# A change to a kernel

A Trainium2 kernel in Tile for eight cores. Each change is traced through the code before it is run; then its result is given, and at the end why.

## The inputs

From the reference program:

~~~python
D_MODEL = 1024
BATCH = 1
SEQ = 256
DEPTH = 2
GLA_HEADS = 4
GLA_KEY = D_MODEL // 2
GLA_VAL = D_MODEL
GLA_DK = GLA_KEY // GLA_HEADS
GLA_DV = GLA_VAL // GLA_HEADS
GLA_GATE_RANK = 16
GLA_TAU = 16.0
GLA_CHUNK = 64
GLA_SPLITS = (GLA_KEY, GLA_KEY, GLA_VAL, GLA_VAL, GLA_GATE_RANK)
GLA_COLS = 2 * GLA_KEY + 2 * GLA_VAL + GLA_GATE_RANK
RWKV_DIM = D_MODEL // 2
RWKV_HEAD = 64
RWKV_HEADS = RWKV_DIM // RWKV_HEAD
RWKV_DECAY_RANK = 64
RWKV_A_RANK = 64
RWKV_G_RANK = 128
RWKV_SPLITS = (RWKV_DIM, RWKV_DECAY_RANK, RWKV_DIM, RWKV_DIM, RWKV_A_RANK, RWKV_G_RANK)
RWKV_COLS = 3 * RWKV_DIM + RWKV_DECAY_RANK + RWKV_A_RANK + RWKV_G_RANK
RWKV_LN_EPS = 64e-5
N_IN = GLA_COLS + RWKV_COLS + 2 * D_MODEL
FFN_DIM = ((8 * D_MODEL // 3 + 255) // 256) * 256
N_EXPERTS = 8
MOE_TOP_K = 2
MOE_FFN = 7 * D_MODEL // 2
N_DENSE = (DEPTH + 1) // 2
N_MOE = DEPTH // 2
NORM_EPS = 1e-6
kernel_name = 'hybrid_gla_rwkv7_moe_adaln'
~~~

The reference program's inputs, by name, type and shape, before any split over the cores:

~~~text
x: bfloat16 [1, 256, 1024]
c: bfloat16 [1, 1024]
w_ada: bfloat16 [2, 1024, 6144]
b_ada: bfloat16 [2, 6144]
ln1_g: bfloat16 [2, 1024]
ln2_g: bfloat16 [2, 1024]
w_in: bfloat16 [2, 1024, 6928]
gla_alpha_up: bfloat16 [2, 16, 512]
gla_alpha_b: bfloat16 [2, 512]
gla_norm_g: bfloat16 [2, 1024]
gla_w_o: bfloat16 [2, 1024, 1024]
rwkv_mu: bfloat16 [2, 1792]
rwkv_w0: bfloat16 [2, 512]
rwkv_w2: bfloat16 [2, 64, 512]
rwkv_a0: bfloat16 [2, 512]
rwkv_a2: bfloat16 [2, 64, 512]
rwkv_g2: bfloat16 [2, 128, 512]
rwkv_k_k: bfloat16 [2, 512]
rwkv_k_a: bfloat16 [2, 512]
rwkv_r_k: bfloat16 [2, 8, 64]
rwkv_lnx_g: bfloat16 [2, 512]
rwkv_lnx_b: bfloat16 [2, 512]
rwkv_w_o: bfloat16 [2, 512, 1024]
w_out: bfloat16 [2, 1024, 1024]
ffn_w1: bfloat16 [1, 1024, 2816]
ffn_w3: bfloat16 [1, 1024, 2816]
ffn_w2: bfloat16 [1, 2816, 1024]
moe_router: bfloat16 [1, 1024, 8]
moe_w1: bfloat16 [1, 8, 1024, 3584]
moe_w3: bfloat16 [1, 8, 1024, 3584]
moe_w2: bfloat16 [1, 8, 3584, 1024]
lnf_g: bfloat16 [1024]
~~~

## The kernel

This version passes the check below. Parts that the changes do not touch are left out, as marked.

~~~python
import math
from concourse import mybir, bass
from concourse.masks import make_identity
from concourse.kernels.custom_comms import mesh
A = mybir.AluOpType
F = mybir.ActivationFunctionType
BF = mybir.dt.bfloat16
F32 = mybir.dt.float32
HF = mybir.dt.float16
X = mybir.AxisListType.X
G8 = [list(range(8))]
ALL = ("core_a", "core_b", "hbm")
KAP = 0.5 * math.exp(-0.5)
NM = 10
H0 = 16
# ... lines 16 to 30 left out
def kernel(tc, ins, outs):
    nc = tc.nc
    V, S, P, D, Q = nc.vector, nc.scalar, nc.gpsimd, nc.sync, nc.tensor
# ... lines 34 to 38 left out
    cst = tc.sbuf_pool(name="cst", bufs=1)
# ... lines 40 to 42 left out
    with cst as cst, wts as wts, act as act, psp as psp:
        cnt = [0]
        def ps(tag="ps"):
# ... lines 46 to 52 stand in the diff
            for lim, tag, b in cls:
                if n <= lim:
                    return act.tile(shape, dt, name=f"{name}_{cnt[0]}", tag=tag, bufs=b)
        def gt(shape, dt, name):
            return at(shape, dt, name, cls=GCLS)
        with tc.manual_schedule(engines={mybir.EngineType.Activation, mybir.EngineType.PE}):
            ident = cst.tile([128, 128], BF, name="ident")
            make_identity(nc, ident[:])
            mhalf = cst.tile([128, 2], F32, name="mhalf")
            V.memset(mhalf[:], -0.5)
            ones_f = cst.tile([128, 64], F32, name="ones_f")
            V.memset(ones_f[:], 1.0)
            identf = cst.tile([128, 128], F32, name="identf")
            V.tensor_copy(identf[:], ident[:])
            ones_b = cst.tile([128, 128], BF, name="ones_b")
            V.memset(ones_b[:], 1.0)
            k8 = cst.tile([8, 128], BF, name="k8")
            V.memset(k8[:], 1.0 / 1024.0)
            c64 = cst.tile([64, 64], BF, name="c64")
# ... lines 72 to 103 left out
            ones8 = cst.tile([8, 128], F32, name="ones8")
            V.memset(ones8[:], 1.0 / 256.0)
            oh = cst.tile([8, 1], F32, name="oh")
            V.tensor_copy(oh[:], prb[:, bass.ds(vpid, 1)])
            V.tensor_scalar(out=sel8[:], in0=ones8[:], scalar1=oh[:, 0:1], scalar2=None, op0=A.mult)
            def after(x, y, sync=True):
                c = mybir.DependencyClass.Sync if sync else mybir.DependencyClass.NoSync
                tc.add_manual_dep(x.ins, y.ins.name, mybir.DependencyInfo(c, mybir.DependencyReason.DATA), reason="order")
            xtok = act.tile([128, 2, 128], BF, name="xtok")
            vrs = [cst.tile([128, 128], BF, name=f"vr{i}") for i in range(3)]
# ... lines 114 to 118 left out
            def vload(g, name, src, n, w=128, c0=0, new=True, eng=None):
                if new:
                    row[name] = (g, nrow[g])
                    nrow[g] += n
                r = row[name][1]
# ... lines 124 to 129 stand in the diff
            vload(0, "ln1", ins["ln1_g"][:, :], 2, eng=S)
            MU = [("rk", [(0, True, 64), (576, True, 64)]), ("vw", [(1088, True, 64), (512, False, 64)]), ("ad", [(1600, False, 64)]),
                  ("gd", [(1664, False, 128)])]
            for nm, parts in MU:
                c0 = 0
                for i, (o, dyn, w) in enumerate(parts):
                    sl = bass.ds(ppid * 64 + o, w) if dyn else slice(o, o + w)
                    vload(1, "mu" + nm, ins["rwkv_mu"][:, sl], 2, w, c0, i == 0)
# ... lines 138 to 155 stand in the diff
                    i = D.dma_start(out=dst, in_=src)
                    if issued:
                        after(i, issued[-1], False)
# ... lines 159 to 165 stand in the diff
            ada_r = {}
            def ada_q(ss):
                def mk(s_):
                    def f():
                        if wada[0] is None:
                            wada[0] = wts.tile([128, 8, 2, 128], BF, name="wada0", tag="moe", bufs=NM)
                        return wada[0][:, :, s_, :], ins["w_ada"][0].rearrange("(k p) c -> p k c", p=128)[:, :, bass.ds(spid * 128 + s_ * 1024, 128)]
                    return f
                queue.extend(mk(s_) for s_ in ss)
            def ada_block_q(l, i, base, n):
                def mk(h):
                    def f():
                        if (l, i) not in ada_r:
                            ada_r[l, i] = wts.tile([128, 8, 128 * n], BF, name=f"wadr{l}{i}", tag="moe", bufs=NM)
                        return ada_r[l, i][:, 4 * h:4 * h + 4, :], ins["w_ada"][l].rearrange("(k p) c -> p k c", p=128)[:, 4 * h:4 * h + 4, bass.ds(spid * 128 * (4 if l == 0 else 6) + base, 128 * n)]
                    return f
                queue.extend([mk(0), mk(1)])
            def small_q():
                queue.append(lambda: (vrs[2][0:6, :], ins["b_ada"][1].rearrange("(s c) -> s c", s=6)[:, bass.ds(spid * 128, 128)]))
                queue.append(lambda: (vrs[2][6:7, :], ins["lnf_g"][:].unsqueeze(0)))
# ... lines 186 to 192 left out
            WB = ("ga", "gb", "pg", "vg", "kg", "q")
# ... lines 194 to 204 left out
            LW = {"w2": ([64, 64], lambda l: ins["rwkv_w2"][l]), "a2": ([64, 64], lambda l: ins["rwkv_a2"][l]),
# ... lines 206 to 209 left out
            def lw_q(l, names):
                def mk(nm):
                    def f():
                        shp, src = LW[nm]
                        lw[l][nm] = wts.tile(shp, BF, name=f"{nm}{l}", tag=nm, bufs=2)
# ... lines 215 to 219 left out
            def ffn_q():
                def one(nm):
                    def f(h):
                        def g():
                            if nm not in fw:
                                fw[nm] = wts.tile([128, 8, 352], BF, name="f" + nm, tag="moe", bufs=NM)
# ... lines 226 to 237 left out
            def moe_src(n, fc, i):
                k0, kn = i * 8 // MSUB, 8 // MSUB
                if n == "w2":
                    src = ins["moe_w2"][0, 0][fc * 512:(fc + 1) * 512, :].rearrange("(f p) c -> p f c", p=128)
# ... lines 242 to 246 left out
            def moe_q(fc):
                def mk(n, i):
                    def f():
                        if (n, fc) not in mw:
                            mw[n, fc] = moe_tile(n, fc)
                        sl, src = moe_src(n, fc, i)
                        return mw[n, fc][:, sl, :], src
# ... lines 254 to 258 left out
            lw_q(0, ("w2", "a2", "g2", "aup"))
            win_q(0, WA[4:])
            FREE = len(queue)
            win_q(0, WB)
            ada_block_q(0, 0, 2048, 4)
            small_q()
            lw_q(0, ("wo", "rwo", "wout"))
# ... lines 266 to 271 stand in the diff
            ada_block_q(1, 1, 384, 3)
            lw_q(1, ("wo", "rwo", "wout"))
            N2 = len(queue) - FREE - N0 - N1
# ... lines 275 to 277 left out
            pump(FREE)
            tabs = []
            def columns(g):
                n = nrow[g]
                pv = ps()
                Q.matmul(pv[:, 0:n], lhsT=vrs[g][:n, :], rhs=ident[:n, :n], start=True, stop=True)
                vec = cst.tile([128, n], F32, name=f"vec{g}")
                V.tensor_copy(vec[:], pv[:, 0:n])
                hlf = cst.tile([128, n], F32, name=f"hlf{g}")
                V.tensor_scalar(out=hlf[:], in0=vec[:], scalar1=0.5, scalar2=None, op0=A.mult)
                t = {"vec": vec, "hlf": hlf}
                if g == 1:
                    t["omv"] = cst.tile([128, n], F32, name="omv")
                    V.tensor_scalar(out=t["omv"][:], in0=vec[:], scalar1=-1.0, scalar2=1.0, op0=A.mult, op1=A.add)
# ... lines 292 to 294 left out
            def vc(name, l=0, n=128, t="vec", a=0):
                g, r = row[name]
                return tabs[g][t][a:n, r + l:r + l + 1]
# ... lines 298 to 302 left out
            V.scalar_tensor_tensor(out=cact[:], in0=cth[:], scalar=1.0, in1=tabs[0]["hlf"][:, 0:8], op0=A.add, op1=A.mult)
# ... lines 304 to 310 left out
            def adaln_rest(l):
# ... lines 312 to 317 left out
                mo = cst.tile([128, nb], F32, name=f"mo{l}")
                V.tensor_copy(mo[:], pm[:, 0:nb])
                moA = cst.tile([128, 8, nb], F32, name=f"moA{l}")
                allgather(moA[:], mo[:], "R p f -> S p R f")
                g, r = row[f"bada{l}"]
                mv = moA[:].rearrange("p r s -> p (r s)").rearrange("p (s b) -> p s b", b=8)[:, :, bass.ds(vpid, 1)].rearrange("p s o -> p (s o)")
                V.tensor_tensor(out=mod[:, l, s0:6], in0=mv, in1=tabs[g]["vec"][:, r + s0:r + 6], op=A.add)
            gp = cst.tile([128, 4], F32, name="gp")
            gh = cst.tile([128, 4], F32, name="gh")
            def gains(l, i):
                s_, nm = ((1, "ln1"), (4, "ln2"))[i]
                V.scalar_tensor_tensor(out=gp[:, 2 * l + i:2 * l + i + 1], in0=mod[:, l, s_:s_ + 1], scalar=1.0, in1=vc(nm, l), op0=A.add, op1=A.mult)
# ... lines 330 to 332 left out
            for t in range(2):
                Q.matmul(pxt[:, t * 128:(t + 1) * 128], lhsT=xtok[:, t, :], rhs=ident[:], start=True, stop=True)
# ... lines 335 to 346 stand in the diff
                V.tensor_copy(ss[:], p1[0:1, 0:256])
                ss8 = at([8, 256], BF, "ss8", 2)
# ... lines 349 to 354 stand in the diff
                S.activation(out=rs[:], in_=lg[:], func=F.Exp, scale=-0.5)
                return rs
            hT = [act.tile([128, 8, 272], HF, name="hT")] * 2
            for h in hT[:1]:
                V.memset(h[:, :, H0 - 1:H0], 0.0)
            def normed(l, which, dt=BF):
# ... lines 361 to 363 left out
                P.tensor_scalar(out=xg[:], in0=xT_cur[0][:], scalar1=gp[:, i:i + 1], scalar2=None, op0=A.mult)
                xs = at([128, 256], F32, "xs", 2)
                V.tensor_tensor(out=xs[:], in0=xg[:], in1=rs[:], op=A.mult)
                hm = at([128, 256], HF, "hm", 2)
                sh = mod[:, l, 3 * which:3 * which + 1]
# ... lines 369 to 374 stand in the diff
            def chunks(t):
                return t.rearrange("p (c t) -> p c t", t=64)
            def mixer(l):
                w, d = win[l], lw[l]
                _, hm, _ = normed(l, 0)
                h = hT[0]
                allgather(h[:, :, H0:H0 + 256], hm[:], "R p f -> S p R f")
                S.preload_act_table_set(EXP_SET)
                if l == 0:
                    columns(1)
                    for i in range(2):
                        V.tensor_scalar(out=rkb[i][:], in0=ones_b[:64, :64], scalar1=vc("r_k", i, 64), scalar2=None, op0=A.mult)
                def proj(c0, M):
                    p = ps()
                    first = None
                    for k in range(8):
# ... lines 391 to 402 stand in the diff
                    return t
                def shifted(o, p, t, nm, a, b):
                    V.scalar_tensor_tensor(out=o, in0=p[a:b, 0:256], scalar=vc("mu" + nm, l, b, "vec", a), in1=t[a:b, :], op0=A.mult, op1=A.add)
                p_rk, first = proj(0, 128)
                if l == 0:
                    pump(N0 + len(WA), first)
                else:
                    pump(NMX, first)
                t = shift_tmp(p_rk, "rk", 128)
                kT = at([64, 256], F32, "kT")
                shifted(kT[:], p_rk, t, "rk", 64, 128)
                sqk = at([64, 256], BF, "sqk")
                S.activation(out=sqk[:], in_=kT[:], func=F.Square, scale=vc("k_k", l, 64))
                rT = at([64, 256], F32, "rT")
                p_vw, _ = proj(128, 128)
                t2 = shift_tmp(p_vw, "vw", 128)
                vw = at([128, 256], HF, "vw")
                shifted(vw[:], p_vw, t2, "vw", 0, 128)
                vb = vw[0:64, :]
                twd = at([64, 256], HF, "twd")
                S.activation(out=twd[:], in_=vw[64:128, :], func=F.Tanh)
                p_ad, _ = proj(384, 80)
                t3 = shift_tmp(p_ad, "ad", 64)
                pss = ps()
                for j in range(2):
                    Q.matmul(pss[:, j:j + 1], lhsT=sqk[:, ts(j)], rhs=ones_b[:64, 0:1], start=True, stop=True)
                ssm = at([128, 2], F32, "ssm")
                V.tensor_scalar(out=ssm[:], in0=pss[:, 0:2], scalar1=1e-24, scalar2=None, op0=A.max)
                inv = at([128, 2], F32, "inv")
                P.tensor_tensor(out=inv[:], in0=ssm[:], in1=mhalf[:], op=A.pow)
                dgi = at([128, 2, 128], F32, "dgi")
# ... lines 434 to 436 left out
                S.activation(out=thw[:], in_=pz[:64, 0:256], func=F.Tanh, scale=0.5, bias=vc("w0", l, 64, "hlf"))
                d1 = at([64, 256], F32, "d1")
# ... lines 439 to 464 stand in the diff
                def seg(ap):
                    return ap.rearrange("p (j c) t -> p j c t", j=2)
                def arv(a_):
# ... lines 468 to 476 stand in the diff
                P.tensor_scalar(out=kf[:], in0=tha[:], scalar1=vc("k_a", l, 64, "hlf"), scalar2=vc("k_a", l, 64, "omh"), op0=A.mult, op1=A.add)
# ... lines 478 to 487 stand in the diff
                for j in range(2):
                    Q.matmul(pA[:, 256 + j * 128:384 + j * 128], lhsT=AR[:, j, 0, :], rhs=bh[:, ts(j)], start=True, stop=True)
                Y = at([128, 2, 128], HF, "Y")
# ... lines 491 to 501 stand in the diff
                S.activation(out=tga[:], in_=p_gab[:, 0:256], func=F.Tanh, scale=0.5)
                tgb = gt([128, 256], F32, "tgb")
# ... lines 504 to 528 stand in the diff
                    V.scalar_tensor_tensor(out=sil[:], in0=thp[:], scalar=1.0, in1=p_g[:, 0:256], op0=A.add, op1=A.mult)
                    lz = gt([128, 256], F32, "lz")
                    S.activation(out=lz[:], in_=ez[:], func=F.Ln, bias=1.0)
                    la = gt([128, 256], F32, "la")
                    P.tensor_tensor(out=la[:], in0=mnz[:], in1=lz[:], op=A.subtract)
                    bc = gt([128, 256], F32, "bc")
                    V.tensor_tensor_scan(out=bc[:], data0=smask[:], data1=la[:], initial=0.0, op0=A.mult, op1=A.add)
                    G["bc"] = bc
                def g2():
                    eb = gt([128, 256], F32, "eb")
                    S.activation(out=eb[:], in_=G["bc"][:], func=F.Exp, scale=1.0 / 16.0)
                    ieb = gt([128, 256], F32, "ieb")
                    S.activation(out=ieb[:], in_=G["bc"][:], func=F.Exp, scale=-1.0 / 16.0)
                    ke = gt([128, 256], BF, "ke")
                    V.tensor_tensor(out=ke[:], in0=G["p_kq"][:, 0:256], in1=ieb[:], op=A.mult)
                    kd = gt([128, 256], BF, "kd")
                    ebl = chunks(eb[:])[:, :, 63:64].to_broadcast([128, 4, 64])
                    P.tensor_tensor(out=chunks(kd[:]), in0=chunks(ke[:]), in1=ebl, op=A.mult)
                    qe = gt([128, 256], BF, "qe")
                    V.scalar_tensor_tensor(out=qe[:], in0=G["p_kq"][:, 256:512], scalar=128 ** -0.5, in1=eb[:], op0=A.mult, op1=A.mult)
                    G.update(eb=eb, ke=ke, kd=kd, qe=qe)
                def g3():
                    pat = ps("pg")
# ... lines 552 to 555 left out
                    pvk = ps("pg")
                    for j in range(2):
                        Q.matmul(pvk[:, ts(j)], lhsT=vgT[:, ts(j)], rhs=ident[:], start=True, stop=True)
                    for j in range(2):
                        Q.matmul(pvk[:, 256 + j * 128:384 + j * 128], lhsT=G["kd"][:, ts(j)], rhs=ident[:], start=True, stop=True)
                    vk = gt([128, 4, 128], HF, "vk")
                    S.activation(out=vk[:].rearrange("p a t -> p (a t)"), in_=pvk[:], func=F.Copy)
                    G.update(att=att, vk=vk)
                def g4(n):
                    vk = G["vk"]
                    if n == 0:
                        G["pkv"] = [ps("pg"), ps("pg")]
                        for m in (0, 2, 1):
                            sl = slice(64 * (m % 2), 64 * (m % 2) + 64)
                            Q.matmul(G["pkv"][m % 2][:, m // 2 * 128:m // 2 * 128 + 128], lhsT=vk[sl, 2 + m // 2, :], rhs=vk[sl, m // 2, :], start=True, stop=True)
                    pkv = G["pkv"][n % 2][:, n // 2 * 128:n // 2 * 128 + 128]
                    gn = gt([128, 128], F32, "gS")
                    if n == 0:
                        V.tensor_copy(gn[:], pkv)
                    else:
# ... lines 576 to 582 stand in the diff
                    pO = ps("pg")
                    for j in range(2):
                        Q.matmul(pO[:, ts(j)], lhsT=G["vk"][:, j, :], rhs=G["att"][:, j, :], start=True, stop=False)
                        for hf_ in range(2):
                            n = 2 * j + hf_
                            if n:
                                Q.matmul(pO[:, n * 64:n * 64 + 64], lhsT=G[n][:], rhs=G["qe"][:, n * 64:n * 64 + 64], start=False, stop=hf_ == 1)
                    S.activation(out=sqo[:], in_=pO[:, 0:256], func=F.Square)
                    po1 = ps("pg")
                    Q.matmul(po1[0:1, 0:256], lhsT=ones_b[:, 0:1], rhs=sqo[:], start=True, stop=True)
                    sso = gt([1, 256], BF, "sso")
                    V.tensor_copy(sso[:], po1[0:1, 0:256])
                    sso8 = gt([8, 256], BF, "sso8")
                    allgather(sso8[:], sso[:], "R p f -> S (R p) f")
                    og = gt([128, 256], F32, "og")
                    V.scalar_tensor_tensor(out=og[:], in0=pO[:, 0:256], scalar=vc("gng", l, 128, "hlf"), in1=sil[:], op0=A.mult, op1=A.mult)
                    G.update(og=og, sso8=sso8)
                def g6():
                    po2 = ps("pg")
                    Q.matmul(po2[:, 0:256], lhsT=sel8[:], rhs=G["sso8"][:], start=True, stop=True)
# ... lines 603 to 617 left out
                def e1():
# ... lines 619 to 623 left out
                    for j in range(2):
                        Q.matmul(pbk[:, j * 128:j * 128 + 64], lhsT=bbar[:, ts(j)], rhs=ident[:64, :64], start=True, stop=True)
                        Q.matmul(pbk[:, j * 128 + 64:j * 128 + 128], lhsT=kbar[:, ts(j)], rhs=ident[:64, :64], start=True, stop=True)
                    BK = at([128, 2, 2, 64], HF, "BK")
                    S.activation(out=BK[:].rearrange("p j a t -> p (j a t)"), in_=pbk[:, 0:256], func=F.Copy)
                    E["BK"] = BK
                def e2():
                    pA2 = ps()
                    for j in range(2):
                        Q.matmul(pA2[:, ts(j)], lhsT=bh[:, ts(j)], rhs=AR[:, j, 1, :], start=True, stop=True)
                        Q.matmul(pA2[:, 256 + j * 128:384 + j * 128], lhsT=kh[:, ts(j)], rhs=AR[:, j, 1, :], start=True, stop=True)
                    E["RbT"] = at([128, 2, 128], HF, "RbT")
                    V.tensor_tensor(out=E["RbT"][:], in0=halves(pA2[:, 0:256]), in1=minc[:], op=A.mult)
                    E["RkT"] = at([128, 2, 128], HF, "RkT")
                    V.tensor_tensor(out=E["RkT"][:], in0=halves(pA2[:, 256:512]), in1=minc[:], op=A.mult)
                def e3():
                    rkk = at([64, 256], HF, "rkk")
                    P.tensor_tensor(out=rkk[:], in0=rT[:], in1=kp[:], op=A.mult)
                    pbn = ps()
                    Q.matmul(pbn[:64, 0:256], lhsT=rkb[l][:], rhs=rkk[:], start=True, stop=True)
                    bon = at([64, 256], F32, "bon")
                    V.tensor_tensor(out=bon[:], in0=pbn[:64, 0:256], in1=vb, op=A.mult)
# ... lines 646 to 651 stand in the diff
                        Q.matmul(pR[:, j * 128:j * 128 + 64], lhsT=AR[:, j, 0, :], rhs=ident[:64, :64], start=True, stop=True)
                        Q.matmul(pR[:, j * 128 + 64:j * 128 + 128], lhsT=AkT[:, j, :], rhs=Vc[:, j, :], start=True, stop=True)
# ... lines 654 to 663 stand in the diff
                YX = [(Y, Xm)]
                def square(i):
                    Y, Xm = YX[i]
# ... lines 667 to 669 left out
                    if i < 4:
                        for j in range(2):
                            Q.matmul(pq[:, ts(j)], lhsT=Y[:, j, :], rhs=Xm[:, j, :], start=True, stop=True)
                    Yn, Xn = at([128, 2, 128], HF, "Y"), None
                    S.activation(out=Yn[:].rearrange("p j t -> p (j t)"), in_=pq[:, 256:512], func=F.Copy)
# ... lines 675 to 678 left out
                def apply(i):
                    pr_ = ps()
                    for j in range(2):
                        Q.matmul(pr_[:, ts(j)], lhsT=YX[i][0][:, j, :], rhs=E["R"][:, ts(j)], start=True, stop=True)
                    Rn = at([128, 256], HF, "R")
# ... lines 684 to 700 stand in the diff
                apply(3)
                e3()
# ... lines 703 to 710 stand in the diff
                pQ = ps()
                for j in range(2):
                    Q.matmul(pQ[:64, ts(j)], lhsT=Rv[:, j, 0, :], rhs=RbT[:, j, :], start=True, stop=True)
                pH = [ps(), ps()]
                for n in (0, 2, 1):
                    j, o = n // 2, 64 * (n % 2)
                    sl = slice(o, o + 64)
                    pe = pH[n % 2][:64, j * 128:j * 128 + 64]
                    Q.matmul(pe, lhsT=BK[sl, j, 0, :], rhs=Rv[sl, j, 1, :], start=True, stop=False)
                    Q.matmul(pe, lhsT=BK[sl, j, 1, :], rhs=Vc[sl, j, :], start=False, stop=True)
                    if n:
                        Q.matmul(pH[n % 2][:64, j * 128 + 64:j * 128 + 128], lhsT=Rv[sl, j, 0, :], rhs=BK[sl, j, 0, :], start=True, stop=True)
                Sb = [None] * 4
                Sb[1] = at([64, 64], HF, "Sb")
                S.activation(out=Sb[1][:], in_=pH[0][:64, 0:64], func=F.Copy)
                Gm = at([64, 2, 64], HF, "Gm")
                Hs = at([64, 2, 64], F32, "Hs")
                for n in (1, 2):
# ... lines 729 to 735 stand in the diff
                    pS = ps()
                    Q.matmul(pS[:64, 0:64], lhsT=Gm[:, n - 1, :], rhs=Sb[n][:], start=True, stop=True)
                    Sb[n + 1] = at([64, 64], HF, "Sb")
                    V.tensor_tensor(out=Sb[n + 1][:], in0=pS[:64, 0:64], in1=Hs[:, n - 1, :], op=A.add)
                sqy = at([64, 256], BF, "sqy")
                pY = ps()
                for j in range(2):
                    Q.matmul(pY[:64, ts(j)], lhsT=Rv[:, j, 1, :], rhs=RbT[:, j, :], start=True, stop=False)
                    Q.matmul(pY[:64, ts(j)], lhsT=Vc[:, j, :], rhs=RkT[:, j, :], start=False, stop=False)
                    for hf_ in range(2):
# ... lines 746 to 755 stand in the diff
                S.activation(out=rsd[:], in_=lnv[:], func=F.Exp, scale=-0.5)
                y1 = at([64, 256], F32, "y1")
                V.scalar_tensor_tensor(out=y1[:], in0=pY[:64, 0:256], scalar=vc("lnx_g", l, 64), in1=rsd[:], op0=A.mult, op1=A.mult)
                y2 = at([64, 256], F32, "y2")
                V.tensor_tensor(out=y2[:], in0=y1[:], in1=E["bl"][:], op=A.add)
                ub = at([64, 256], HF, "ub")
# ... lines 762 to 773 stand in the diff
                ma = at([128, 256], F32, "ma")
                V.scalar_tensor_tensor(out=ma[:], in0=tga[:], scalar=1.0, in1=pya[:, 0:256], op0=A.add, op1=A.mult)
                pyb = ps()
                for k in range(4):
                    Q.matmul(pyb[:, 0:256], lhsT=d["rwo"][:, k, :], rhs=ubA[:, k, :], start=k == 0, stop=k == 3)
                mb = at([128, 256], F32, "mb")
                V.scalar_tensor_tensor(out=mb[:], in0=tgb[:], scalar=1.0, in1=pyb[:, 0:256], op0=A.add, op1=A.mult)
                mg = at([128, 256], HF, "mg")
# ... lines 782 to 787 stand in the diff
                xn = at([128, 256], F32, "xT", 2)
                V.scalar_tensor_tensor(out=xn[:], in0=pxo[:, 0:256], scalar=gh[:, 2 * l:2 * l + 1], in1=xT_cur[0][:], op0=A.mult, op1=A.add)
                xT_cur[0] = xn
            def ffn(l):
                _, hm, _ = normed(l, 1)
                h = hT[1]
                allgather(h[:, :, H0:H0 + 256], hm[:], "R p f -> S p R f")
                S.preload_act_table_set(EXP_SET)
                acs = []
                first = None
                for j, (m0, M) in enumerate(MT):
                    p1, p3 = ps(), ps()
                    for pp, nm in ((p1, "w1"), (p3, "w3")):
                        for k in range(8):
# ... lines 802 to 808 stand in the diff
                    V.scalar_tensor_tensor(out=u[:M], in0=th[:M], scalar=1.0, in1=p1[:M, 0:256], op0=A.add, op1=A.mult)
# ... lines 810 to 817 stand in the diff
                        Q.matmul(p[:, 0:256], lhsT=fw["w2"][:M, j, k, :], rhs=acs[j][:M, k, :], start=j == 0 and k == 0, stop=j == 2 and k == 7)
                xn = at([128, 256], F32, "xT", 2)
                V.scalar_tensor_tensor(out=xn[:], in0=p[:, 0:256], scalar=mod[:, l, 5:6], in1=xT_cur[0][:], op0=A.mult, op1=A.add)
                xT_cur[0] = xn
            W = 128
            def moe(l):
                xs, hm, sh = normed(l, 1)
                S.preload_act_table_set(EXP_SET)
                pump(len(queue), None)
                hf = at([128, 256], F32, "hf")
                V.tensor_scalar(out=hf[:], in0=xs[:], scalar1=sh, scalar2=None, op0=A.add)
                rtf = cst.tile([128, 8], F32, name="rtf")
# ... lines 830 to 836 left out
                allgather(lgA[:], lgp[:], "R p f -> S p R f")
                pt = ps()
                for t in range(2):
                    Q.matmul(pt[:, t * 128:(t + 1) * 128], lhsT=hm[:, t * 128:(t + 1) * 128], rhs=ident[:], start=True, stop=True)
# ... lines 841 to 847 stand in the diff
                for t in range(2):
                    V.max(out=mx[:, t, :], in_=lg[:, t * 8:(t + 1) * 8])
                le = at([128, 2], F32, "le")
# ... lines 851 to 861 left out
                V.tensor_scalar(out=den[:], in0=ee[:, 0, :], scalar1=1.0, scalar2=None, op0=A.add)
# ... lines 863 to 882 left out
                def experts(st, weights):
                    s0 = st * W
                    heT = at([128, 8, W], HF, "heT")
                    for q4 in range(2):
                        pg = ps()
# ... lines 888 to 924 left out
                    for q2 in range(4):
# ... lines 926 to 929 left out
                        dst = part[:, 2 * q2:2 * q2 + 2, :].rearrange("p m s -> p (m s)")
# ... lines 931 to 941 left out
                for r in range(8):
                    Q.matmul(px[:, 0:256], lhsT=ident[:], rhs=got[:, r, :], start=r == 0, stop=r == 7)
                xn = at([128, 256], F32, "xT", 2)
                V.scalar_tensor_tensor(out=xn[:], in0=px[:, 0:256], scalar=mod[:, l, 5:6], in1=xT_cur[0][:], op0=A.mult, op1=A.add)
# ... lines 946 to 959 left out
            V.scalar_tensor_tensor(out=yf[:], in0=xT_cur[0][:], scalar=vc("lnf", 0), in1=rs[:], op0=A.mult, op1=A.mult)
            pf = ps()
            for t in range(2):
# ... lines 963 to 969 stand in the diff
~~~

## The check

Each version is built for the chip and then run in the instruction-level simulator with its race detector on. The run must end, and the outputs must be finite and agree with the reference within bounds. A version can fail by a data race, a semaphore race, a deadlock, NaN or inf, wrong values, a read of memory that it has not written, or a refusal by the build. The simulator fills memory that was never written with NaN and refuses most reads of bytes that still belong to an earlier tile. Tile gives a tile its slot at its first write; tiles of one tag take their slots in the order in which the code first writes them, while other ready work may be reordered; a deadlock over slots is found when the kernel is built.

## Change 1, to the kernel above

~~~diff
--- before.py
+++ after.py
@@ -46,7 +46,7 @@
             cnt[0] += 1
             return psp.tile([128, 512], F32, name=f"ps{cnt[0]}", tag=tag, bufs=5 if tag == "ps" else 3)
         CLS = ((64, "s64", 16), (256, "s256", 10), (512, "s512", 18), (1024, "s1k", 16), (2048, "s2k", 5), (4096, "s4k", 5))
-        GCLS = ((256, "g256", 2), (512, "g512", 12), (1024, "g1k", 14))
+        GCLS = ((256, "g256", 4), (512, "g512", 12), (1024, "g1k", 14))
         def at(shape, dt, name, bufs=1, cls=CLS):
             n = math.prod(shape[1:]) * (4 if dt == F32 else 2)
             cnt[0] += 1
@@ -124,6 +124,7 @@
                 (eng or P).dma_start(out=vrs[g][r:r + n, c0:c0 + w], in_=src)
             def bada(g, l, q, eng):
                 vload(g, f"bada{l}", ins["b_ada"][l].rearrange("(s c) -> s c", s=6)[:, bass.ds(q * 128, 128)], 6, eng=eng)
+            S.preload_act_table_set("exp_and_others")
             vload(0, "c", ins["c"][0].rearrange("(k p) -> k p", p=128), 8, eng=D)
             D.dma_start(out=xtok[:], in_=ins["x"][0].rearrange("(t p) d -> p t d", p=128))
             bada(0, 0, apid, S)
@@ -138,18 +139,19 @@
                     c0 += w
             for nm in ("k_k", "w0", "a0"):
                 vload(1, nm, ins["rwkv_" + nm][:, :], 2, 64)
-            for nm in ("k_a", "lnx_g", "lnx_b"):
-                vload(1, nm, ins["rwkv_" + nm][:, :], 2, 64, eng=S)
-            vload(1, "r_k", ins["rwkv_r_k"][:, 0, :], 2, 64, eng=S)
-            vload(1, "alb", ins["gla_alpha_b"][:, :], 2, eng=S)
-            vload(1, "gng", ins["gla_norm_g"][:, :], 2, eng=S)
-            vload(1, "ln2", ins["ln2_g"][:, :], 2, eng=S)
+            def late_loads():
+                for nm in ("k_a", "lnx_g", "lnx_b"):
+                    vload(1, nm, ins["rwkv_" + nm][:, :], 2, 64, eng=S)
+                vload(1, "r_k", ins["rwkv_r_k"][:, 0, :], 2, 64, eng=S)
+                vload(1, "alb", ins["gla_alpha_b"][:, :], 2, eng=S)
+                vload(1, "gng", ins["gla_norm_g"][:, :], 2, eng=S)
+                vload(1, "ln2", ins["ln2_g"][:, :], 2, eng=S)
             row["bada1"], row["lnf"] = (2, 0), (2, 6)
             nrow[2] = 7
             rtb = cst.tile([128, 8], BF, name="rtb")
             queue = []
             issued = []
-            DEPTH = 3
+            DEPTH = 4
             def pump(n, gate=None):
                 for _ in range(min(n, len(queue))):
                     dst, src = queue.pop(0)()
@@ -159,7 +161,7 @@
                     if gate is not None:
                         after(i, gate)
                         gate = None
-                    if len(issued) >= DEPTH and len(issued) >= FREE:
+                    if len(issued) >= DEPTH:
                         after(i, issued[-DEPTH])
                     issued.append(i)
             wada = [None, None]
@@ -266,6 +268,7 @@
             ffn_q()
             N0 = len(queue) - FREE
             win_q(1, WA + WB)
+            NWB = 4
             N1 = len(queue) - FREE - N0
             lw_q(1, ("w2", "a2", "g2", "aup"))
             ada_block_q(1, 0, 0, 3)
@@ -335,12 +338,17 @@
             xT = at([128, 256], F32, "xT", 2)
             V.tensor_copy(xT[:], pxt[:, 0:256])
             LN_SET, EXP_SET = "natural_log_exp_and_others", "exp_and_others"
-            def allgather(dst, src, pat, sizes=None):
-                mesh.tile_mesh_allgather_device(tc, dst, src, pat, sizes, replica_groups=G8)
+            def allgather(dst, src, pat, sizes=None, stream=None):
+                mesh.tile_mesh_allgather_device(tc, dst, src, pat, sizes, replica_groups=G8, stream=stream)
+            first_norm = [0]
+            NW = 14
             def rstd(xT, nm):
                 sq = at([128, 256], BF, "sq", 2)
                 S.activation(out=sq[:], in_=xT[:], func=F.Square)
                 S.preload_act_table_set(LN_SET)
+                if first_norm:
+                    first_norm.pop()
+                    late_loads()
                 p1 = ps()
                 Q.matmul(p1[0:1, 0:256], lhsT=ones_b[:, 0:1], rhs=sq[:], start=True, stop=True)
                 ss = at([1, 256], BF, "ss", 2)
@@ -349,6 +357,7 @@
                 allgather(ss8[:], ss[:], "R p f -> S (R p) f")
                 p2 = ps()
                 Q.matmul(p2[:, 0:256], lhsT=k8[:], rhs=ss8[:], start=True, stop=True)
+                warm(NW)
                 lg = at([128, 256], F32, "lnms", 2)
                 S.activation(out=lg[:], in_=p2[:, 0:256], func=F.Ln, bias=eps6[:, 0:1])
                 rs = at([128, 256], F32, "rs", 2)
@@ -369,6 +378,12 @@
                 V.tensor_scalar(out=hm[:], in0=xs[:], scalar1=sh, scalar2=None, op0=A.add)
                 return xs, hm, sh
             xT_cur = [xT]
+            wz = cst.tile([128, 256], BF, name="wz")
+            V.memset(wz[:], 0.0)
+            def warm(n):
+                p = ps()
+                for _ in range(n):
+                    Q.matmul(p[:, 0:256], lhsT=ident[:], rhs=wz[:], start=True, stop=True)
             ts = lambda j: slice(j * 128, (j + 1) * 128)
             def halves(t):
                 return t.rearrange("p (j t) -> p j t", j=2)
@@ -391,12 +406,10 @@
                         i = Q.matmul(p[:M, 0:257], lhsT=w[:, k, c0:c0 + M], rhs=h[:, k, H0 - 1:H0 + 256], start=k == 0, stop=k == 7)
                         first = first or i
                     return p, first
-                def gproj(*cs):
-                    p = ps("pg")
-                    for a_, c0 in enumerate(cs):
-                        for k in range(8):
-                            i = Q.matmul(p[:, a_ * 256:a_ * 256 + 256], lhsT=w[:, k, c0:c0 + 128], rhs=h[:, k, H0:H0 + 256], start=k == 0, stop=k == 7)
-                    return p, i
+                def gproj(p, a_, c0):
+                    for k in range(8):
+                        i = Q.matmul(p[:, a_ * 256:a_ * 256 + 256], lhsT=w[:, k, c0:c0 + 128], rhs=h[:, k, H0:H0 + 256], start=k == 0, stop=k == 7)
+                    return i
                 def shift_tmp(p, nm, M):
                     t = at([128, 256], F32, "shtmp")
                     S.activation(out=t[:M], in_=p[:M, 1:257], func=F.Identity, scale=vc("mu" + nm, l, M, "omv"))
@@ -439,26 +452,27 @@
                 V.tensor_scalar(out=d1[:], in0=thw[:], scalar1=1.0, scalar2=None, op0=A.add)
                 cl = at([64, 256], F32, "cl")
                 V.tensor_tensor_scan(out=cl[:], data0=smask[:64, :], data1=d1[:], initial=0.0, op0=A.mult, op1=A.add)
+                adb = at([64, 256], HF, "adb")
+                shifted(adb[:], p_ad, t3, "ad", 0, 64)
+                pza = ps()
+                Q.matmul(pza[:64, 0:256], lhsT=d["a2"][:], rhs=adb[:], start=True, stop=True)
+                tha = at([64, 256], F32, "tha")
+                S.activation(out=tha[:], in_=pza[:64, 0:256], func=F.Tanh, scale=0.5, bias=vc("a0", l, 64, "hlf"))
+                pab = gt([16, 256], HF, "pab")
+                S.activation(out=pab[:], in_=p_ad[64:80, 1:257], func=F.Copy)
                 LamX = at([64, 4, 65], F32, "LamX")
                 V.memset(LamX[:, :, 0:1], 1.0)
                 Lam, Lamp = LamX[:, :, 1:65], LamX[:, :, 0:64]
                 S.activation(out=Lam, in_=chunks(cl[:]), func=F.Exp, scale=-KAP)
                 iLam = at([64, 256], F32, "iLam")
                 S.activation(out=iLam[:], in_=cl[:], func=F.Exp, scale=KAP)
-                for j in range(2):
-                    V.tensor_scalar(out=dgi[:, j, :], in0=identf[:], scalar1=inv[:, j:j + 1], scalar2=None, op0=A.mult)
-                adb = at([64, 256], HF, "adb")
-                shifted(adb[:], p_ad, t3, "ad", 0, 64)
-                pab = gt([16, 256], HF, "pab")
-                S.activation(out=pab[:], in_=p_ad[64:80, 1:257], func=F.Copy)
+                V.tensor_tensor(out=dgi[:], in0=identf[:].unsqueeze(1).to_broadcast([128, 2, 128]),
+                                in1=inv[:].unsqueeze(2).to_broadcast([128, 2, 128]), op=A.mult)
                 p_gd, _ = proj(256, 128)
                 pin = ps()
                 for j in range(2):
                     Q.matmul(pin[:64, ts(j)], lhsT=ones_f[:], rhs=dgi[:, j, :], start=True, stop=True)
-                pza = ps()
-                Q.matmul(pza[:64, 0:256], lhsT=d["a2"][:], rhs=adb[:], start=True, stop=True)
-                tha = at([64, 256], F32, "tha")
-                S.activation(out=tha[:], in_=pza[:64, 0:256], func=F.Tanh, scale=0.5, bias=vc("a0", l, 64, "hlf"))
+                t4 = shift_tmp(p_gd, "gd", 128)
                 kkn = at([64, 256], F32, "kkn")
                 V.scalar_tensor_tensor(out=kkn[:], in0=kT[:], scalar=vc("k_k", l, 64), in1=pin[:64, 0:256], op0=A.mult, op1=A.mult)
                 AR = at([64, 2, 2, 128], BF, "AR")
@@ -468,9 +482,9 @@
                     return AR[:, :, a_, :].rearrange("p j (c t) -> p j c t", c=2)
                 V.scalar_tensor_tensor(out=arv(0), in0=seg(chunks(kkn[:])), scalar=-1.0, in1=seg(Lamp), op0=A.mult, op1=A.mult)
                 av = at([64, 256], F32, "av")
-                V.tensor_scalar(out=av[:], in0=tha[:], scalar1=0.5, scalar2=0.5, op0=A.mult, op1=A.add)
+                P.tensor_scalar(out=av[:], in0=tha[:], scalar1=0.5, scalar2=0.5, op0=A.mult, op1=A.add)
                 ai = at([64, 256], F32, "ai")
-                V.tensor_tensor(out=ai[:], in0=av[:], in1=iLam[:], op=A.mult)
+                P.tensor_tensor(out=ai[:], in0=av[:], in1=iLam[:], op=A.mult)
                 bh = at([64, 256], BF, "bh")
                 V.tensor_tensor(out=bh[:], in0=kkn[:], in1=ai[:], op=A.mult)
                 kf = at([64, 256], F32, "kf")
@@ -478,10 +492,13 @@
                 kp = at([64, 256], F32, "kp")
                 P.tensor_tensor(out=kp[:], in0=kT[:], in1=kf[:], op=A.mult)
                 kh = at([64, 256], BF, "kh")
-                t4 = shift_tmp(p_gd, "gd", 128)
                 pz2 = ps("pg")
                 Q.matmul(pz2[:, 0:256], lhsT=d["aup"][:], rhs=pab[:], start=True, stop=True)
-                p_gab, _ = gproj(1024, 1152)
+                p_gab = ps("pg")
+                gproj(p_gab, 0, 1024)
+                azb = gt([128, 256], F32, "azb")
+                S.activation(out=azb[:], in_=pz2[:, 0:256], func=F.Abs, bias=vc("alb", l))
+                gproj(p_gab, 1, 1152)
                 pA = ps()
                 for j in range(2):
                     Q.matmul(pA[:, j * 128:(j + 1) * 128], lhsT=bh[:, ts(j)], rhs=AR[:, j, 0, :], start=True, stop=True)
@@ -491,11 +508,9 @@
                 V.tensor_tensor(out=Y[:], in0=halves(pA[:, 0:256]), in1=mstr[:], op=A.mult)
                 Xm = at([128, 2, 128], HF, "Xm")
                 V.tensor_tensor(out=Xm[:], in0=halves(pA[:, 256:512]), in1=mlow[:], op=A.mult)
-                V.scalar_tensor_tensor(out=kh[:], in0=kp[:], scalar=1.0 / 64.0, in1=iLam[:], op0=A.mult, op1=A.mult)
                 gdT = at([128, 256], F32, "gdT")
                 shifted(gdT[:], p_gd, t4, "gd", 0, 128)
-                azb = gt([128, 256], F32, "azb")
-                S.activation(out=azb[:], in_=pz2[:, 0:256], func=F.Abs, bias=vc("alb", l))
+                V.scalar_tensor_tensor(out=kh[:], in0=kp[:], scalar=1.0 / 64.0, in1=iLam[:], op0=A.mult, op1=A.mult)
                 mnz = gt([128, 256], F32, "mnz")
                 V.tensor_scalar(out=mnz[:], in0=pz2[:, 0:256], scalar1=vc("alb", l), scalar2=0.0, op0=A.add, op1=A.min)
                 tga = gt([128, 256], F32, "tga")
@@ -504,25 +519,18 @@
                 S.activation(out=tgb[:], in_=p_gab[:, 256:512], func=F.Tanh, scale=0.5)
                 ez = gt([128, 256], F32, "ez")
                 S.activation(out=ez[:], in_=azb[:], func=F.Exp, scale=-1.0)
+                p_g = ps("pg")
+                gproj(p_g, 0, 896)
                 thg = at([128, 256], F32, "thg")
-                S.activation(out=thg[:], in_=gdT[:], func=F.Tanh, scale=0.5)
-                p_g, _ = gproj(896, 768)
+                thp = gt([128, 256], F32, "thp")
+                vgT = gt([128, 256], HF, "vgT")
+                sil = gt([128, 256], F32, "sil")
+                sg = at([128, 256], HF, "sg")
                 pvc = ps()
                 for j in range(2):
                     Q.matmul(pvc[:, j * 64:(j + 1) * 64], lhsT=vb[:, ts(j)], rhs=cen[:], start=True, stop=True)
                 Vc = at([128, 2, 64], HF, "Vc")
                 V.tensor_copy(Vc[:], halves(pvc[:, 0:128]))
-                thp = gt([128, 256], F32, "thp")
-                S.activation(out=thp[:], in_=p_g[:, 0:256], func=F.Tanh, scale=0.5)
-                S.preload_act_table_set(LN_SET)
-                vgT = gt([128, 256], HF, "vgT")
-                S.activation(out=vgT[:], in_=p_g[:, 256:512], func=F.Copy)
-                sil = gt([128, 256], F32, "sil")
-                sg = at([128, 256], HF, "sg")
-                P.tensor_scalar(out=sg[:], in0=thg[:], scalar1=0.5, scalar2=0.5, op0=A.mult, op1=A.add)
-                pK = ps()
-                for j in range(2):
-                    Q.matmul(pK[:, ts(j)], lhsT=kh[:, ts(j)], rhs=AR[:, j, 0, :], start=True, stop=True)
                 AkT = at([128, 2, 128], HF, "AkT")
                 G = {}
                 def g1():
@@ -576,7 +584,7 @@
                         V.scalar_tensor_tensor(out=gn[:], in0=G["gS"][:], scalar=G["eb"][:, n * 64 + 63:n * 64 + 64], in1=pkv, op0=A.mult, op1=A.add)
                     G["gS"] = gn
                     gb = gt([128, 128], BF, f"gSb{n}")
-                    P.tensor_copy(gb[:], gn[:])
+                    S.activation(out=gb[:], in_=gn[:], func=F.Copy)
                     G[n + 1] = gb
                 def g5():
                     sqo = gt([128, 256], BF, "sqo")
@@ -646,6 +654,9 @@
                     E["bl"] = at([64, 256], F32, "bl")
                     P.tensor_scalar(out=E["bl"][:], in0=bon[:], scalar1=vc("lnx_b", l, 64), scalar2=None, op0=A.add)
                 def e0():
+                    pK = ps()
+                    for j in range(2):
+                        Q.matmul(pK[:, ts(j)], lhsT=kh[:, ts(j)], rhs=AR[:, j, 0, :], start=True, stop=True)
                     V.tensor_tensor(out=AkT[:], in0=halves(pK[:, 0:256]), in1=mstr[:], op=A.mult)
                     pR = ps()
                     for j in range(2):
@@ -654,10 +665,15 @@
                     R = at([128, 256], HF, "R")
                     S.activation(out=R[:], in_=pR[:, 0:256], func=F.Copy)
                     E["R"] = R
-                def e4():
-                    G["p_kq"], last = gproj(640, 512)
+                def e6():
+                    S.activation(out=thg[:], in_=gdT[:], func=F.Tanh, scale=0.5)
+                    S.activation(out=thp[:], in_=p_g[:, 0:256], func=F.Tanh, scale=0.5)
+                    S.preload_act_table_set(LN_SET)
+                    P.tensor_scalar(out=sg[:], in0=thg[:], scalar1=0.5, scalar2=0.5, op0=A.mult, op1=A.add)
+                def e7():
+                    S.activation(out=vgT[:], in_=p_g[:, 256:512], func=F.Copy)
                     if l == 0:
-                        pump(len(WB))
+                        pump(NWB)
                 def e5():
                     shifted(rT[:], p_rk, t, "rk", 0, 64)
                     V.tensor_tensor(out=arv(1), in0=seg(chunks(rT[:])), in1=seg(Lam), op=A.mult)
@@ -684,17 +700,22 @@
                     V.tensor_tensor(out=Rn[:], in0=pr_[:, 0:256], in1=E["R"][:], op=A.add)
                     E["R"] = Rn
                 square(0)
+                p_kq = G["p_kq"] = ps("pg")
+                gproj(p_kq, 0, 640)
+                e6()
                 e0()
-                e4()
                 square(1)
                 apply(0)
+                gproj(p_kq, 1, 512)
                 e5()
                 g1()
                 square(2)
                 apply(1)
+                gproj(p_g, 1, 768)
                 e2()
                 square(3)
                 apply(2)
+                e7()
                 e1()
                 g2()
                 square(4)
@@ -703,8 +724,6 @@
                 apply(4)
                 g3()
                 apply(5)
-                for n in range(3):
-                    g4(n)
                 R = E["R"]
                 Rv = R[:].rearrange("p (j a t) -> p j a t", j=2, a=2)
                 BK, RbT, RkT = E["BK"], E["RbT"], E["RkT"]
@@ -729,7 +748,9 @@
                     o = 128 * (n // 2)
                     V.scalar_tensor_tensor(out=Gm[:, n - 1, :], in0=identf[:64, :64], scalar=Lam[:, n, 63:64],
                                            in1=pH[n % 2][:64, o + 64:o + 128], op0=A.mult, op1=A.add)
-                    V.tensor_copy(Hs[:, n - 1, :], pH[n % 2][:64, o:o + 64])
+                    S.activation(out=Hs[:, n - 1, :], in_=pH[n % 2][:64, o:o + 64], func=F.Copy)
+                for n in range(3):
+                    g4(n)
                 Qm = at([64, 2, 128], HF, "Qm")
                 V.tensor_tensor(out=Qm[:], in0=halves(pQ[:64, 0:256]), in1=AR[:, :, 1, :], op=A.add)
                 for n in range(1, 3):
@@ -746,10 +767,10 @@
                         n = 2 * j + hf_
                         if n:
                             Q.matmul(pY[:64, n * 64:n * 64 + 64], lhsT=Sb[n][:], rhs=Qm[:, j, hf_ * 64:hf_ * 64 + 64], start=False, stop=hf_ == 1)
-                g5()
                 S.activation(out=sqy[:], in_=pY[:64, 0:256], func=F.Square)
                 pvr = ps()
                 Q.matmul(pvr[:64, 0:256], lhsT=c64[:], rhs=sqy[:], start=True, stop=True)
+                g5()
                 lnv = at([64, 256], F32, "lnv")
                 S.activation(out=lnv[:], in_=pvr[:64, 0:256], func=F.Ln, bias=epsl[:64, 0:1])
                 rsd = at([64, 256], F32, "rsd")
@@ -762,12 +783,13 @@
                 V.tensor_tensor(out=ub[:], in0=y2[:], in1=E["gT"][:], op=A.mult)
                 g6()
                 ubA = at([128, 4, 256], HF, "ubA")
-                allgather(ubA[:], ub[:], "R (q k) t -> S (R q) k t", {"q": 16})
+                allgather(ubA[:], ub[:], "R (q k) t -> S (R q) k t", {"q": 16}, "b")
                 uaA = G["uaA"]
                 if l == 0:
                     adaln_rest(0)
                     gate_half(0)
                     gains(0, 1)
+                warm(10)
                 pya = ps()
                 for k in range(8):
                     Q.matmul(pya[:, 0:256], lhsT=d["wo"][:, k, :], rhs=uaA[:, k, :], start=k == 0, stop=k == 7)
@@ -782,6 +804,7 @@
                 V.tensor_tensor(out=mg[:], in0=ma[:], in1=mb[:], op=A.add)
                 mgA = at([128, 8, 256], HF, "mgA")
                 allgather(mgA[:], mg[:], "R (q k) t -> S (R q) k t", {"q": 16})
+                warm(10)
                 pxo = ps()
                 for k in range(8):
                     Q.matmul(pxo[:, 0:256], lhsT=d["wout"][:, k, :], rhs=mgA[:, k, :], start=k == 0, stop=k == 7)
@@ -802,7 +825,7 @@
                             i = Q.matmul(pp[:M, 0:256], lhsT=fw[nm][:, k, m0:m0 + M], rhs=h[:, k, H0:H0 + 256], start=k == 0, stop=k == 7)
                             first = first or i
                     if j == 0:
-                        pump(N2, first)
+                        pump(N2 + len(WB) - NWB, first)
                     th = at([128, 256], F32, "fth", 2)
                     S.activation(out=th[:M], in_=p1[:M, 0:256], func=F.Tanh, scale=0.5)
                     u = at([128, 256], F32, "fu", 2)
@@ -810,8 +833,9 @@
                     a = at([128, 256], HF, "fa", 3)
                     V.scalar_tensor_tensor(out=a[:M], in0=p3[:M, 0:256], scalar=0.5, in1=u[:M], op0=A.mult, op1=A.mult)
                     aA = at([128, 8, 256], HF, f"faA{j}")
-                    allgather(aA[:M], a[:M], "R p f -> S p R f")
+                    allgather(aA[:M], a[:M], "R p f -> S p R f", None, "b" if j == 1 else None)
                     acs.append(aA)
+                warm(8)
                 p = ps()
                 for j, (m0, M) in enumerate(MT):
                     for k in range(8):
@@ -841,7 +865,7 @@
                 hk = at([128, 2, 128], HF, "hk")
                 S.activation(out=hk[:].rearrange("p t d -> p (t d)"), in_=pt[:, 0:256], func=F.Copy)
                 hkA = at([128, 8, 256], HF, "hkA")
-                allgather(hkA[:], hk[:].rearrange("p t d -> p (t d)"), "R p f -> S p R f")
+                allgather(hkA[:], hk[:].rearrange("p t d -> p (t d)"), "R p f -> S p R f", None, "b")
                 lg = at([128, 16], F32, "lg")
                 V.tensor_reduce(out=lg[:], in_=lgA[:].rearrange("p r e -> p e r"), axis=X, op=A.add)
                 mx = at([128, 2, 8], F32, "mx")
@@ -963,7 +987,7 @@
                 Q.matmul(pf[:, t * 128:(t + 1) * 128], lhsT=yf[:, t * 128:(t + 1) * 128], rhs=ident[:], start=True, stop=True)
             yk = at([128, 256], BF, "yk")
             V.tensor_copy(yk[:], pf[:, 0:256])
-            ykA = at([128, 8, 256], BF, "ykA")
-            allgather(ykA[:], yk[:], "R p f -> S p R f")
+            ykA = at([128, 2, 8, 128], BF, "ykA")
+            allgather(ykA[:], halves(yk[:]), "R p t d -> S p t R d")
             for t in range(2):
-                (D if t == 0 else S).dma_start(out=out[0, t * 128:(t + 1) * 128, :].rearrange("p (r d) -> p r d", r=8), in_=ykA[:, :, t * 128:(t + 1) * 128])
+                (D if t == 0 else S).dma_start(out=out[0, t * 128:(t + 1) * 128, :], in_=ykA[:, t, :, :].rearrange("p r d -> p (r d)"))
~~~

### Trace

1. The diff in order.
- `GCLS`: tag `g256` goes from 2 to 4 buffers of 256 B.
- An ACT table preload for `"exp_and_others"` is added before the first loads.
- `late_loads()` wraps the S-issued loads into `vrs[1]`; it runs inside the first `rstd`.
- `DEPTH` goes 3 to 4, and the `FREE` test leaves the pump's spacing condition.
- `NWB = 4`; `e7` pumps 4, and `ffn` pumps `N2 + len(WB) - NWB`.
- `allgather` gains `stream`; "b" is passed for `ubA`, `hkA` and the `j == 1` ffn gather.
- `warm(n)`: `wz` [128,256] BF in `cst`, one `ps` tile, n matmuls. Called in `rstd`, twice in `mixer`, once in `ffn`.
- `gproj(p, a_, c0)` writes one half of a given bank. `p_gab`, `p_g` and `p_kq` are filled in halves.
- `adb`, `pza`, `tha`, `pab`, `t4`, `azb` move up; `dgi` becomes one broadcast op; `av` and `ai` go to GpSimd; `kh` moves below `gdT`.
- `e4` goes; `e6` and `e7` are new; `pK` moves into `e0`.
- `gb` and `Hs` move to ScalarE; the `g4` loop moves after `Hs`; `g5` moves after `pvr`.
- `ykA` becomes [128,2,8,128], with a new gather pattern and a contiguous store.

2. `late_loads`. Does anything read group 1 before its rows exist? `columns(1)` runs in `mixer(0)` after `normed(l, 0)`, and the kernel text shows `rstd` producing `rs` for `normed`. The first `rstd` pops `first_norm` and fills rows `k_a` to `ln2`, so `n = nrow[1]` in `columns(1)` counts them. `gains(0, 1)`, which needs `ln2`, stands after that in `mixer`. `ln1`, used earlier, is loaded to group 0. The DMAs write `vrs[1]` under the name that the `columns` matmul reads, so Tile orders them. Closed by `if l == 0: columns(1)`.

3. Queue counts. Previously the pumps were `FREE`, `N0 + len(WA)`, `len(WB)` = 6, then `N2`. Now they are `FREE`, `N0 + len(WA)`, 4, then `N2 + 6 - 4`. The sums agree, so the queue stands at the same item when `mixer(1)` begins. The last two pieces of `win[1]` are now written in `ffn(0)`, before any `mixer(1)` read in trace order. The spacing test: for item 0 to 3, `len(issued) >= 4` is false; item 4 waits for item 0, item 5 for item 1, the last for the fourth before it. Each wait points backwards, so it adds no cycle by itself.

4. `warm`. Is `wz` defined and written before use? `rstd` names `warm` only when called; the definitions follow `xT_cur = [xT]`, ahead of any `mixer` call, and `V.memset(wz[:], 0.0)` writes all 256 columns. Operands are BF in SBUF, 1024 B of fp32 per partition in one bank, each matmul with `start=True, stop=True`. The tile has no reader, so its release depends on PE alone. Could its slot wait for something later on PE? In `rstd`, `p1` is released by `ss`. Before `pya`, `pY` goes with `y1` and `pvr` with `lnv`, neither needing the warm matmuls. In `ffn` the three `p1`/`p3` pairs are read by activations and VectorE ops that do not depend on `warm(8)`. No cycle.

5. PSUM halves. Does a second group in one bank destroy the first? The Trainium skill's PSUM page says `first_mm` clears the bits of the bank and not the data, so only an unfinished group is harmed. `gproj(p_g, 0, 896)` ends with `stop` at k=7 before `gproj(p_g, 1, 768)` starts; likewise `p_kq` 640 then 512 and `p_gab` 1024 then 1152. Columns match the old pairs. Bank collision: `thp` (ACT) and `sil` (VectorE, in `g1`) read `p_g[:, 0:256]` before PE writes the other half. Both reads precede that write in the code, and Tile serializes same-bank accesses within a tensor. `vgT` in `e7` follows the second half, and `pvk` in `g3` follows `e7`.

6. `pg` slots, three of them. `pz2`, `p_gab`, `p_g` take all. The fourth, `p_kq`, needs one of them free; the readers of `pz2` are `azb` on ACT and `mnz` on VectorE, both before `square(0)` in code and neither waiting on `p_kq`. `pat` can take the slot that `tga`/`tgb` free. `pvk` can take the slot of `p_g` or `p_kq`; `e7` and `g2` stand ahead of `g3`. Two `pkv` tiles follow once `att` and `vk` have read. `pO` and `po1` follow the `gn` reads. No slot waits on a later PE instruction.

7. `ps` slots, five. Order is `p_rk`, `p_vw`, `p_ad`, `pss`, then the hidden `pz`, then `pza`, which can take the slot of `p_vw`, released by `t2` and `vw`. `pza`'s operand `adb` needs `t3`, issued on ACT before `thw`. `p_gd` and `pin` then use slots that `ssm` or `thw` free. `p_rk` stays until `e5`; `p_gd` until `gdT`. `pK` is now short-lived. Four other slots suffice for the squares.

8. ACT is in manual order, so moving `gb` there may block. Would the third `gb` wait for a slot? With two buffers it would wait for PE's use of `G[1]` in `g5`, while PE first waits for `pvr` on `sqy`, which stands after `gb` on ACT: a cycle. `GCLS` now gives four, and `gSb0` to `gSb2` need three. In layer 1 one slot is still unused and the three others were released by layer 0's `pO`. `gb` itself needs only `gn`, from `pkv`, whose matmuls precede the `pS` loop on PE. Closed.

9. `g5` after `pvr`. PE issues `pvr` after `sqy`, then `pO`, and `po1` waits for `sqo`. ACT runs `sqy`, `sqo`, `lnv`; `sqo` needs `pO`, which waits for `G[1..3]` and for `pvr` on PE, already fed. No loop.

10. ACT tables. `tha`, `thg`, `thp`, `tga`, `tgb` all precede `S.preload_act_table_set(LN_SET)` in `e6`; `lz` in `g1` and the later Exp, Ln, Square and Copy follow it. `azb` comes before too. The skill's ScalarE page places exp and ln together in that set.

11. GpSimd operands: `av` reads `tha`, `ai` reads `av` and `iLam`; all SBUF, so the no-PSUM rule holds. `Hs` on ACT reads PSUM and writes fp32 SBUF. `dgi[p,j,c] = identf[p,c] * inv[p,j]`, both inputs starting at partition 0, the same values as the two old ops.

12. SBUF tags. `azb` to `og` make 14 `g1k` tiles per layer against 14 slots. `thg` and `sg` are merely written later. `t4` needs an `s1k` slot, but earlier ones (`thw`, `d1`, `cl`, `dgi`) are freed by ops independent of it. Growth is 512 B for `g256` and 512 B for `wz`; the total cannot be formed.

13. Output. `ykA` holds 2·8·128·2 = 4096 B, still `s4k`. `halves(yk[:])` has column t·128+d; the gather puts it at [p,t,R,d], and the store writes column r·128+d of row t·128+p, as before.

14. Streams. The body of `tile_mesh_allgather_device` is not printed; whether "b" and the default keep separate semaphores and buffers cannot be traced. Nothing printed contradicts it; each gather on "b" has its own destination tile.

15. Nothing traced fails. The riskiest access is the second-half write of `p_g` beside its first-half readers, closed by their earlier code position and the bank-level dependency; the `g256` growth closes the ACT cycle. The forecast is a pass, with the unseen stream code as the remaining doubt.

Verdict before the run: it passes the check (chance of passing: 82 in 100).

### Result

The version passed the check.

## Why change 1 passed

A near version deadlocked:

~~~text
concourse.bass_interp.DeadlockException: Deadlock detected!
Tile gSb2_142_738 (needed by I-739, InstActivation from kernel.py::587) is waiting for a slot of tag 'g256' of pool 'act' (bufs=2); all of that tag's slots are held by gSb0_138_730, gSb1_140_734.
If the tiles on a line above must be live at the same time, raise bufs= for their tag or give some of them another tag.
Core 0, ins I-759, InstActivation from kernel.py::770 deadlocked waiting for instruction I-739, InstActivation from kernel.py::587 to start in instruction I-759
Core 0, ins I-761, InstMatmult from kernel.py::772 deadlocked waiting for instruction I-759, InstActivation from kernel.py::770 to complete in instruction I-761
[cut]
~~~

From that version to this one:

~~~diff
--- before.py
+++ after.py
@@ -47,5 +47,5 @@
             return psp.tile([128, 512], F32, name=f"ps{cnt[0]}", tag=tag, bufs=5 if tag == "ps" else 3)
         CLS = ((64, "s64", 16), (256, "s256", 10), (512, "s512", 18), (1024, "s1k", 16), (2048, "s2k", 5), (4096, "s4k", 5))
-        GCLS = ((256, "g256", 2), (512, "g512", 12), (1024, "g1k", 14))
+        GCLS = ((256, "g256", 4), (512, "g512", 12), (1024, "g1k", 14))
         def at(shape, dt, name, bufs=1, cls=CLS):
             n = math.prod(shape[1:]) * (4 if dt == F32 else 2)
~~~

The easiest place to break is the ScalarE copy `S.activation(out=gb[:], in_=gn[:], func=F.Copy)`. Each `gb` is [128, 128] BF, 256 B, so `gt` puts it in tag `g256`. One `mixer` call makes three.

The near version had `("g256", 2)`. Its message says that `gSb2_142_738`, needed by I-739, waits while gSb0 and gSb1 hold both slots; I-759 (`sqy`, line 770 by the hunk headers) waits for I-739 to start; I-761, a matmul (into `pvr`, line 772), waits for I-759. The code supplies the cut remainder: `g5()` now stands after `pvr`, and its `pO` matmul with `lhsT=G[n][:]` at n = 1 must run before gSb0 can be released. Activation and PE are both in `manual_schedule`, so neither can step past its blocked instruction. That closes the cycle, on a slot rule the message states.

With `("g256", 4)` the third tile starts at once. In layer 1 it meets slots released by layer 0's `pO`.

Before change 1 two slots sufficed: `P.tensor_copy(gb[:], gn[:])` ran on GpSimd, outside the manual list, so a waiting copy did not hold up `sqy`, and `g5()` stood ahead of `sqy` and `pvr`, so PE could read `G[1]` without them. The build stops at the deadlock, so the near version gives no program.

On a chip. No chip run of this version is shown, and a pass in the simulator leaves that open.

The trace in hindsight. The forecast was right, by the right cause. Step 8 decided it: it named the third `gb`, PE's use of `G[1]` in `g5`, and `pvr` waiting on `sqy`, the chain that the near run prints up to its cut, and it counted three tiles against four slots. Recounted: `wz` adds 512 B, two more `g256` slots add 512 B, and the printed `gt` tiles of 1024 B number 14, `vk` among them.



Steps 2, 6 and 7 leaned on left-out lines (the `rstd` call inside `normed`, `att`, `pz`), and step 3 on the unseen `win_q` queueing one piece per name. The pass settles, for the simulator, step 14's doubt over stream "b" and step 12's space total that could not be formed.

To carry over. When a copy moves onto a manually ordered engine and the reader that frees its slot moves behind other work, count the tiles of that tag that must be live together against `bufs`, then follow both engines' orders for a cycle.
